# A change to a kernel

A Trainium2 kernel in Tile. Each change is traced through the code before it is run; then its result is given, and at the end why.

## The inputs

From the reference program:

~~~python
D_MODEL = 1024
BATCH = 1
SEQ = 512
DEPTH = 1
N_HEADS = 16
HEAD_DIM = 64
N_KV = 4
GROUP = N_HEADS // N_KV
ROPE_DIM = HEAD_DIM // 4
ROPE_THETA = 500000.0
CMP_BLOCK = 32
CMP_STRIDE = 16
CMP_HIDDEN = 4 * HEAD_DIM
SEL_BLOCK = 64
SEL_TOPK = 16
WINDOW = 512
Q_BLOCK = 128
CONV_DIM = D_MODEL
CONV_WIDTH = 31
D_FF = ((8 * D_MODEL // 3 + 255) // 256) * 256
EPS = 1e-6
kernel_name = "hybrid_nsa_conformer_gated_block"
SPLIT_SIZES = [N_HEADS * HEAD_DIM] + [N_KV * HEAD_DIM] * 6 + [3 * N_HEADS, CONV_DIM, CONV_DIM, D_MODEL, D_MODEL]
IN_COLS = sum(SPLIT_SIZES)
_first_inputs = setup_inputs
_narrow_inputs = setup_inputs
~~~

The reference program's inputs, by name, type and shape:

~~~text
x: float32 [1, 512, 1024]
positions: int32 [1, 512]
norm_mix_g: float32 [1024]
w_in: float32 [1024, 6704]
cmp_k_pos: float32 [32, 64]
cmp_k_w1: float32 [2048, 256]
cmp_k_w2: float32 [256, 64]
cmp_v_pos: float32 [32, 64]
cmp_v_w1: float32 [2048, 256]
cmp_v_w2: float32 [256, 64]
conv_w: float32 [31, 1, 1024]
conv_b: float32 [1024]
conv_norm_g: float32 [1024]
conv_norm_b: float32 [1024]
w_conv_out: float32 [1024, 1024]
b_conv_out: float32 [1024]
w_out: float32 [1024, 1024]
norm_ffn_g: float32 [1024]
w_ffn_gate: float32 [1024, 2816]
w_ffn_up: float32 [1024, 2816]
w_ffn_down: float32 [2816, 1024]
norm_final_g: float32 [1024]
~~~

## The kernel

This version passes the check below.

~~~python
import math
from contextlib import ExitStack
import concourse.bass as bass
import concourse.tile as tile
from concourse import mybir
from concourse._compat import with_exitstack
from concourse.masks import make_identity
F32 = mybir.dt.float32
F32R = mybir.dt.float32r
BF = mybir.dt.bfloat16
I32 = mybir.dt.int32
AF = mybir.ActivationFunctionType
OP = mybir.AluOpType
AX = mybir.AxisListType
PSUM = bass.MemoryType.PSUM
D = 1024
S = 512
KT = D // 128
NT = S // 128
DFF = 2816
FT = DFF // 128
TAPS = 31
NCMP = 32
THETA = 500000.0
EPS = 1e-6
NEG = -1e30
TWO_PI = 2.0 * math.pi
C_Q, C_KC, C_VC, C_KS, C_VS, C_KW, C_VW = 0, 1024, 1280, 1536, 1792, 2048, 2304
C_GN, C_UA, C_UB, C_GA, C_GC = 2560, 2608, 3632, 4656, 5680
@with_exitstack
def hybrid_block(
    ctx: ExitStack,
    tc: tile.TileContext,
    x, positions, norm_mix_g, w_in,
    cmp_k_pos, cmp_k_w1, cmp_k_w2, cmp_v_pos, cmp_v_w1, cmp_v_w2,
    conv_w, conv_b, conv_norm_g, conv_norm_b, w_conv_out, b_conv_out,
    w_out, norm_ffn_g, w_ffn_gate, w_ffn_up, w_ffn_down, norm_final_g,
    out,
):
    nc = tc.nc
    x2 = x.rearrange("b s d -> (b s) d")
    o2 = out.rearrange("b s d -> (b s) d")
    cp = ctx.enter_context(tc.tile_pool(name="const", bufs=1))
    wp = ctx.enter_context(tc.tile_pool(name="weights", bufs=6))
    rp = ctx.enter_context(tc.tile_pool(name="res", bufs=2, side="right"))
    apstack = ExitStack()
    ap = apstack.enter_context(tc.tile_pool(name="acts", bufs=16, side="right"))
    psum_a = ExitStack()
    ps = psum_a.enter_context(tc.tile_pool(name="ps", bufs=1, space=PSUM))
    bstack = ExitStack()
    bp = bstack.enter_context(tc.tile_pool(name="mid", bufs=8))
    kp = bstack.enter_context(tc.tile_pool(name="keys", bufs=4))
    astack = ExitStack()
    pa = astack.enter_context(tc.tile_pool(name="att", bufs=1))
    def acts(name, dt=F32):
        return ap.tile([128, S], dt, name=name, tag="A")
    def mid(name, tag="Z"):
        return bp.tile([128, 544 if tag == "Z" else S], F32, name=name, tag=tag)
    phase = {"early": True, "n": 0, "lo_dve": False, "fine": False}
    def dense(name):
        tag = "dense"
        if phase["early"] and phase["lo_dve"]:
            phase["n"] += 1
            tag = ("sc", "dense")[phase["n"] % 2]
        return ps.tile([128, 512], F32, name=name, tag=tag, bufs=2 if tag == "dense" else 3)
    def scp(name):
        return ps.tile([128, 512], F32, name=name, tag="sc", bufs=3)
    def trp(name):
        return ps.tile([128, 512], F32, name=name, tag="tr", bufs=2)
    idn = cp.tile([128, 128], F32, name="idn")
    make_identity(nc, idn)
    idb = cp.tile([128, 128], BF, name="idb")
    nc.vector.tensor_copy(idb, idn)
    ones = cp.tile([128, 128], F32, name="ones")
    nc.vector.memset(ones, 1.0 / D)
    half = cp.tile([128, 4], F32, name="half")
    nc.vector.memset(half, -0.5)
    epsc = cp.tile([128, 1], F32, name="epsc")
    nc.vector.memset(epsc, EPS)
    def rstd_of(ss, n):
        r = cp.tile([128, n], F32, name="rstd", tag="rstd", bufs=4)
        nc.vector.tensor_scalar(r, ss, 1.0 / D, EPS, op0=OP.mult, op1=OP.add)
        nc.gpsimd.tensor_tensor(r, r, half[:, :n], op=OP.pow)
        return r
    warm = cp.tile([128, 1], F32, name="warm")
    nc.scalar.activation(warm, epsc, AF.Square)
    hs = [pa.tile([128, 1056], F32, name=f"x{t}", tag="S4", bufs=4) for t in range(NT)]
    def load_x(t):
        nc.sync.dma_start(hs[t][:, :D], x2[t * 128:(t + 1) * 128, :])
    WG = 2
    def wload_raw(src, k0, nk, c0, ncol):
        pieces = []
        for a in range(0, nk, WG):
            n = min(WG, nk - a)
            raw = wp.tile([128, WG, 256], F32, name="wr", tag="wr", bufs=6)
            r0 = (k0 + a) * 128
            nc.sync.dma_start(raw[:, :n, :ncol],
                              src[r0:r0 + n * 128, c0:c0 + ncol].rearrange("(k p) n -> p k n", p=128))
            pieces.append((raw, n))
        return pieces
    def wload(src, k0, nk, c0, ncol, pieces=None, on_dve=None, tile=None):
        on_dve = phase["lo_dve"] if on_dve is None else on_dve
        eng = nc.vector if on_dve else nc.gpsimd
        tile = tile or (lambda name: wp.tile([128, WG, 256], F32R, name=name, tag=name))
        res = []
        for raw, n in pieces or wload_raw(src, k0, nk, c0, ncol):
            hi, lo = tile("wh"), tile("wl")
            st = n if phase["early"] else min(n, 2)
            for a in range(0, n, st):
                sl = slice(a, min(a + st, n))
                nc.scalar.copy(hi[:, sl, :ncol], raw[:, sl, :ncol])
                eng.tensor_sub(lo[:, sl, :ncol], raw[:, sl, :ncol], hi[:, sl, :ncol].bitcast(F32))
            res += [(hi[:, j, :], lo[:, j, :]) for j in range(n)]
        return res
    def wload_wide(src, k, c0, ncol=512):
        wide = [wp.tile([128, WG, 256], dt, name=n, tag=n, bufs=6 if n == "wr" else None)
                .rearrange("p a b -> p (a b)") for n, dt in (("wr", F32), ("wh", F32R), ("wl", F32R))]
        raw, hi, lo = (w[:, :ncol] for w in wide)
        nc.sync.dma_start(raw, src[k * 128:(k + 1) * 128, c0:c0 + ncol])
        nc.scalar.copy(hi, raw)
        (nc.vector if phase["lo_dve"] else nc.gpsimd).tensor_sub(lo, raw, hi.bitcast(F32))
        return hi, lo
    load_x(0)
    load_x(1)
    raw0 = [wload_raw(w_in, 4 * kh, 4, C_UB, 256) for kh in range(2)]
    load_x(2)
    load_x(3)
    vst = pa.tile([48, 128], F32, name="vst", tag="pt", bufs=5)
    vecs = [norm_mix_g, conv_b, conv_norm_g, conv_norm_b, b_conv_out, norm_ffn_g]
    for i, v in enumerate(vecs):
        nc.scalar.dma_start(vst[8 * i:8 * i + 8, :], v.rearrange("(a p) -> a p", p=128))
    pv0 = trp("tvec")
    nc.tensor.transpose(pv0[:, :48], vst, idn[:48, :48])
    vec = cp.tile([128, 6, 8], F32, name="vec")
    nc.vector.tensor_copy(vec.rearrange("p a b -> p (a b)"), pv0[:, :48])
    g_mix, cb, lng, lnb, bco, g_ffn = (vec[:, i, :] for i in range(6))
    hT_hi = [acts(f"hThi{k}", F32R) for k in range(KT)]
    hT_lo = [acts(f"hTlo{k}", F32R) for k in range(KT)]
    ws0 = []
    def norm_x(ts):
        rs = []
        for t in ts:
            ss = cp.tile([128, 1], F32, name="ss", tag="ss", bufs=4)
            sq = pa.tile([128, D], BF, name="xsq", tag="pt", bufs=5)
            nc.scalar.activation(sq, hs[t][:, :D], AF.Square, accum_out=ss)
            rs.append(rstd_of(ss, 1))
        for j in range(2):
            for t, r in zip(ts, rs):
                h = hs[t][:, 512 * j:512 * j + 512]
                last = nc.vector.tensor_scalar(h, h, r, None, op0=OP.mult)
        return last.ins
    for th in range(2):
        if th == 0:
            scaled = norm_x((0, 1))
        else:
            with tc.issue_after(evac.ins):
                norm_x((2, 3))
        hsl = slice(256 * th, 256 * th + 256)
        for k in range(KT):
            p = trp("hT")
            for j in range(2):
                nc.tensor.transpose(p[:, j * 128:(j + 1) * 128], hs[2 * th + j][:, k * 128:(k + 1) * 128], idn)
            ev = nc.scalar.activation(hT_hi[k][:, hsl], p[:, :256], AF.Copy, scale=g_mix[:, k:k + 1])
            if k == 1:
                evac = ev
            nc.vector.scalar_tensor_tensor(hT_lo[k][:, hsl], p[:, :256], g_mix[:, k:k + 1],
                                           hT_hi[k][:, hsl].bitcast(F32), op0=OP.mult, op1=OP.subtract)
            if th == 0 and k in (1, 4):
                with tc.issue_after(scaled):
                    ws0.append(wload(None, 0, 4, 0, 256, pieces=raw0[len(ws0)], on_dve=True))
    pst = cp.tile([4, 128], I32, name="pst")
    nc.sync.dma_start(pst, positions.rearrange("b (a p) -> (b a) p", p=128))
    cst = pa.tile([124, 2, 128], F32, name="cst", tag="pt", bufs=5)
    nc.sync.dma_start(
        cst, conv_w.rearrange("j o (a p) -> (j o a) p", p=128).rearrange("(u r) p -> r u p", r=124))
    def mm3(o, lh, ll, rh, rl, first, last):
        nc.tensor.matmul(o, lh, rh, start=first, stop=False, skip_group_check=True)
        nc.tensor.matmul(o, lh, rl, start=False, stop=False, skip_group_check=True)
        nc.tensor.matmul(o, ll, rh, start=False, stop=last, skip_group_check=True)
    def chan_g(src, c0, act_hi, act_lo, evac, ncol=256, halves=((0, S),), ws=None):
        nm_ = (ncol + 127) // 128
        given, ws = ws, ws or []
        def part(p, m, kh, kk, n0=0, n1=S):
            wh, wl = ws[kh][kk]
            w = min(128, ncol - 128 * m)
            sl = slice(128 * m, 128 * m + w)
            k = 4 * kh + kk
            mm3(p[:w, n0:n1], wh[:, sl], wl[:, sl], act_hi[k][:, n0:n1], act_lo[k][:, n0:n1],
                k == 0, k == KT - 1)
        fine = phase["fine"]
        if fine:
            ws.append(wload(src, 0, 4, c0, ncol))
            yield 0
        p = [dense("pch") for _ in range(nm_)]
        for n0, n1 in halves:
            for kh in range(2):
                if not fine and not given and n0 == 0:
                    ws.append(wload(src, 4 * kh, 4, c0, ncol))
                for m in range(nm_):
                    if fine and m == 0 and kh == 0:
                        ws.append(wload(src, 4, 4, c0, ncol))
                    for kk in range(4):
                        part(p[m], m, kh, kk, n0, n1)
                        if fine and kk < 3:
                            yield 640
                    if kh and n1 == S:
                        evac(m, p[m])
                    if fine:
                        yield 640
                if not fine:
                    yield 0
    def tok_g(src, c0, act_hi, act_lo, evac, tts=(0, 1, 2, 3)):
        nu = len(tts) // 2
        ws = []
        def part(p, u, kh, j, kk):
            wh, wl = ws[kh][kk]
            t = tts[2 * u + j]
            sl = slice(128 * t, 128 * t + 128)
            k = 4 * kh + kk
            mm3(p[:, 256 * j:256 * j + 256], act_hi[k][:, sl], act_lo[k][:, sl], wh, wl,
                k == 0 and j == 0, k == KT - 1)
        fine = phase["fine"]
        if fine:
            ws.append(wload(src, 0, 4, c0, 256))
            yield 0
        p = [dense("ptk") for _ in range(nu)]
        for kh in range(2):
            if not fine:
                ws.append(wload(src, 4 * kh, 4, c0, 256))
            elif kh == 0:
                ws.append(wload(src, 4, 4, c0, 256))
            for u in range(nu):
                for j in range(2):
                    for kk in range(4):
                        part(p[u], u, kh, j, kk)
                        if fine and kk % 2 and (kk, j) != (3, 1):
                            yield 640
                if kh:
                    evac(tts[2 * u], p[u].rearrange("p (j c) -> p j c", j=2))
                if fine:
                    yield 640
            if not fine:
                yield 0
    def chan(*a, **k):
        for _ in chan_g(*a, **k):
            pass
    def tok(*a, **k):
        for _ in tok_g(*a, **k):
            pass
    pc0 = trp("tcw")
    for u in range(2):
        nc.tensor.transpose(pc0[:, u * 124:(u + 1) * 124], cst[:, u, :], idn[:124, :124])
    cw = cp.tile([128, TAPS, 8], F32, name="cw")
    nc.vector.tensor_scalar(cw.rearrange("p a b -> p (a b)"), pc0[:, :248], 0.5, None, op0=OP.mult)
    psf = cp.tile([4, 128], F32, name="psf")
    nc.vector.tensor_copy(psf, pst)
    pp0 = trp("tpos")
    nc.tensor.transpose(pp0[:, :4], psf, idn[:4, :4])
    post = cp.tile([128, NT], F32, name="post")
    nc.vector.tensor_copy(post, pp0[:, :4])
    inv = cp.tile([128, 8], F32, name="inv")
    for i in range(8):
        nc.vector.memset(inv[:, i:i + 1], float(THETA ** (-(2.0 * i) / 16.0)))
    ang = cp.tile([128, NT, 8], F32, name="ang")
    nc.vector.tensor_tensor(ang, post[:, :, None].to_broadcast([128, NT, 8]),
                            inv[:, None, :].to_broadcast([128, NT, 8]), op=OP.mult)
    MAGIC = 12582912.0
    kq = cp.tile([128, NT, 8], F32, name="kq")
    nc.vector.tensor_scalar(kq, ang, 1.0 / TWO_PI, None, op0=OP.mult)
    nc.vector.tensor_scalar(kq, kq, MAGIC, None, op0=OP.add)
    nc.vector.tensor_scalar(kq, kq, MAGIC, None, op0=OP.subtract)
    rest = TWO_PI
    for bits in (7, 15, 24, None):
        if bits is None:
            part = rest
        else:
            q = 2.0 ** (bits - 3)
            part = math.floor(rest * q) / q if bits < 24 else math.floor(rest * 2.0 ** 23) / 2.0 ** 23
        rest -= part
        nc.vector.scalar_tensor_tensor(ang, kq, -part, ang, op0=OP.mult, op1=OP.add)
    nc.vector.tensor_scalar(ang, ang, 3.1415925, -3.1415925, op0=OP.min, op1=OP.max)
    mdiag = cp.tile([128, 288], BF, name="mdiag")
    nc.gpsimd.memset(mdiag, 0.0)
    for b in range(2):
        v = mdiag[:, 160 * b:160 * b + 128]
        nc.gpsimd.affine_select(out=v, in_=v, pattern=[[-1, 128]], compare_op=OP.is_ge, fill=NEG,
                                base=0, channel_multiplier=1)
    mcmp = []
    for i in range(NT):
        m = mdiag[:, 128:160] if i == 0 else cp.tile([128, NCMP], BF, name=f"mcmp{i}")
        if i:
            nc.gpsimd.memset(m, 0.0)
        nc.gpsimd.affine_select(out=m, in_=m, pattern=[[-16, NCMP]], compare_op=OP.is_ge, fill=NEG,
                                base=128 * i - 31, channel_multiplier=1)
        mcmp.append(m)
    valid = cp.tile([128, 1], F32, name="valid")
    nc.gpsimd.memset(valid, 1.0)
    nc.gpsimd.affine_select(out=valid, in_=valid, pattern=[[0, 1]], compare_op=OP.is_ge, fill=0.0,
                            base=-31, channel_multiplier=1)
    zs = [mid("z") for _ in range(8)]
    z_done = [None]
    def ub_g(c, **kw):
        def ev(m, p):
            z = zs[2 * c + m]
            nc.vector.memset(z[:, 0:TAPS - 1], 0.0)
            z_done[0] = nc.scalar.activation(z[:, TAPS - 1:TAPS - 1 + S], p, AF.Tanh, scale=0.5).ins
        return chan_g(w_in, C_UB + 256 * c, hT_hi, hT_lo, ev, **kw)
    def ua_g(c):
        def ev(m, p):
            z = zs[2 * c + m][:, TAPS - 1:TAPS - 1 + S]
            nc.vector.scalar_tensor_tensor(z, z, 1.0, p, op0=OP.add, op1=OP.mult)
        return chan_g(w_in, C_UA + 256 * c, hT_hi, hT_lo, ev)
    def run_all(*gens):
        gens = list(gens)
        while gens:
            for g_ in list(gens):
                if next(g_, gens) is gens:
                    gens.remove(g_)
    run_all(ub_g(0, halves=((0, 256), (256, S)), ws=ws0))
    sn = cp.tile([128, NT, 8], F32, name="sn")
    cs = cp.tile([128, NT, 8], F32, name="cs")
    with tc.issue_after(z_done[0]):
        nc.scalar.activation(sn, ang, AF.Sin)
        nc.scalar.activation(cs, ang, AF.Sin, scale=0.5)
    nc.vector.tensor_mul(cs, cs, cs)
    nc.vector.tensor_scalar(cs, cs, -2.0, 1.0, op0=OP.mult, op1=OP.add)
    cos2 = cp.tile([128, NT, 2, 8], F32, name="cos2")
    nc.vector.tensor_copy(cos2, cs[:, :, None, :].to_broadcast([128, NT, 2, 8]))
    nsn = cp.tile([128, NT, 8], F32, name="nsn")
    nc.vector.tensor_scalar(nsn, sn, -1.0, None, op0=OP.mult)
    rope = (cos2.rearrange("p t a b -> p t (a b)"), nsn, sn)
    run_all(ua_g(0))
    for c in range(1, 3):
        run_all(ub_g(c))
        run_all(ua_g(c))
    gate = cp.tile([128, NT, 48], F32, name="gate")
    def rope_rows(p, u, nh, dst):
        c2, ns, sp = rope
        pv = p.rearrange("p j (h d) -> p j h d", d=64)
        tb = lambda a, n: a[:, u:u + 2, None, :].to_broadcast([128, 2, nh, n])
        A = pa.tile([128, 2, nh, 16], F32, name="ropeA", tag="ropeA", bufs=1)
        B = pa.tile([128, 2, nh, 16], F32, name="ropeB", tag="ropeB", bufs=1)
        nc.vector.tensor_tensor(A, pv[:, :, :, 0:16], tb(c2, 16), op=OP.mult)
        nc.vector.tensor_tensor(B[:, :, :, 0:8], pv[:, :, :, 8:16], tb(ns, 8), op=OP.mult)
        nc.vector.tensor_tensor(B[:, :, :, 8:16], pv[:, :, :, 0:8], tb(sp, 8), op=OP.mult)
        dst(A, B)
    ktile = [kp.tile([128, 1056], F32R, name=f"kst{g}", tag="K") for g in range(4)]
    def key_blk(j, b):
        o = 544 + 128 * j if b else 128 * (3 - j)
        return slice(o, o + 128)
    def roped_tokens(c0, evT):
        tiles = []
        def ev(u, p):
            kd = pa.tile([128, 2, 4, 64], F32, name="kd", tag="pt", bufs=5)
            nc.scalar.copy(kd[:, :, :, 16:64], p.rearrange("p j (h d) -> p j h d", d=64)[:, :, :, 16:64])
            def dst(A, B):
                nc.vector.tensor_add(kd[:, :, :, 0:16], A, B)
            rope_rows(p, u, 4, dst)
            tiles.append(kd)
        yield from tok_g(w_in, c0, hT_hi, hT_lo, ev)
        for gp in range(2):
            q = trp("tk")
            for t in range(NT):
                src = tiles[t // 2][:, t % 2, 2 * gp:2 * gp + 2, :].rearrange("p g d -> p (g d)")
                nc.tensor.transpose(q[:, 128 * t:128 * t + 128], src, idn)
            evT(gp, q)
    def cmp_raw(c0, roped):
        raw = [pa.tile([128, S], F32, name="kcraw", tag="q", bufs=8) for _ in range(2)]
        def evT(gp, q):
            for gg in range(2):
                v = q[64 * gg:64 * gg + 64, :].rearrange("p (u a) -> p a u", a=2)
                for a in range(2):
                    nc.scalar.copy(raw[gp][64 * a:64 * a + 64, 256 * gg:256 * gg + 256], v[:, a, :])
        if roped:
            run_all(roped_tokens(c0, evT))
            return raw
        tiles = []
        def ev(u, p):
            kd = pa.tile([128, 2, 4, 64], F32, name="kd", tag="pt", bufs=5)
            nc.scalar.copy(kd.rearrange("p j h d -> p j (h d)"), p)
            tiles.append(kd)
        tok(w_in, c0, hT_hi, hT_lo, ev)
        for gp in range(2):
            q = trp("tv")
            for t in range(NT):
                src = tiles[t // 2][:, t % 2, 2 * gp:2 * gp + 2, :].rearrange("p g d -> p (g d)")
                nc.tensor.transpose(q[:, 128 * t:128 * t + 128], src, idn)
            evT(gp, q)
        return raw
    def cmp_prep(raw, pos, w2):
        pstg = pa.tile([16, 128], F32, name="pstg", tag="pstg", bufs=1)
        nc.scalar.dma_start(pstg, pos.rearrange("(j a) d -> j (a d)", a=2))
        pp = trp("tposc")
        nc.tensor.transpose(pp[:, :16], pstg, idn[:16, :16])
        pt = pa.tile([128, 16], F32, name="cpos", tag="cpos", bufs=1)
        nc.vector.tensor_copy(pt, pp[:, :16])
        w2t = pa.tile([128, 2, 64], F32, name="w2t", tag="w2t", bufs=1)
        nc.scalar.dma_start(w2t, w2.rearrange("(k p) n -> p k n", p=128))
        parts = []
        for ab in range(2):
            tmp = rp.tile([128, 1024], F32, name="kctmp", tag="qd")
            hi = pa.tile([128, 1056], F32R, name="kchi", tag="S4", bufs=4)
            lo = pa.tile([128, 1056], F32R, name="kclo", tag="S4", bufs=4)
            for gp in range(2):
                nc.vector.tensor_tensor(tmp[:, 512 * gp:512 * gp + 512].rearrange("p (n j) -> p n j", j=8),
                                        raw[gp].rearrange("p (n j) -> p n j", j=8),
                                        pt[:, None, 8 * ab:8 * ab + 8].to_broadcast([128, 64, 8]), op=OP.add)
            nc.scalar.copy(hi[:, :1024], tmp)
            nc.vector.tensor_sub(lo[:, :1024], tmp, hi[:, :1024].bitcast(F32))
            if ab:
                nc.vector.memset(hi[:, 1024:1032].bitcast(F32), 0.0)
                nc.vector.memset(lo[:, 1024:1032].bitcast(F32), 0.0)
            parts.append((hi, lo))
        return parts, w2t
    def cmp_mlp(prep, w1, res):
        parts, w2t = prep
        hp = ps.tile([128, 512], F32, name="phid", tag="pv", bufs=1)
        for ab in range(2):
            hi, lo = parts[ab]
            for q4 in range(2):
                ws = wload(w1, 8 * ab + 4 * q4, 4, 0, 256)
                for kk in range(4):
                    j = 4 * q4 + kk
                    o = j + 8 * ab
                    mm3(hp[:, :256], hi[:, o:o + 1017:8], lo[:, o:o + 1017:8], *ws[kk],
                        ab == 0 and j == 0, ab == 1 and j == 7)
                yield
        hid = pa.tile([128, 256], F32, name="hid", tag="pt", bufs=5)
        nc.scalar.activation(hid, hp[:, :256], AF.Silu)
        res.extend((hid, w2t))
    def hid_T(hid):
        tp = trp("thid")
        for kk in range(2):
            nc.tensor.transpose(tp[:, 128 * kk:128 * kk + 128], hid[:, 128 * kk:128 * kk + 128], idn)
        return tp
    def fin_k(hid, w2t):
        tp = hid_T(hid)
        hT = pa.tile([128, 2, 128], F32, name="hTk", tag="pt", bufs=5)
        nc.vector.tensor_copy(hT.rearrange("p a b -> p (a b)"), tp[:, :256])
        o = trp("pkc")
        for kk in range(2):
            nc.tensor.matmul(o[:64, :128], w2t[:, kk, :], hT[:, kk, :], start=(kk == 0), stop=(kk == 1))
        for g in range(4):
            sl = slice(32 * g, 32 * g + 32)
            nc.scalar.copy(ktile[g][0:64, 512:544], o[:64, sl])
            nc.vector.tensor_sub(ktile[g][64:128, 512:544], o[:64, sl], ktile[g][0:64, 512:544].bitcast(F32))
    vcmp = pa.tile([128, 4, 128], F32R, name="vcmp")
    nc.gpsimd.memset(vcmp.bitcast(F32), 0.0)
    def fin_v(hid, w2t):
        tp = hid_T(hid)
        hT = pa.tile([128, 2, 4, 2, 32], F32, name="hTv", tag="pt", bufs=5)
        tv = tp[:, :256].rearrange("p (k g n) -> p k g n", k=2, g=4)
        for kk in range(2):
            nc.vector.tensor_copy(hT[:, kk], tv[:, kk, :, None, :].to_broadcast([128, 4, 2, 32]))
        o = trp("pvc")
        for g in range(4):
            for kk in range(2):
                nc.tensor.matmul(o[:64, 64 * g:64 * g + 64], hT[:, kk, g].rearrange("p a n -> p (a n)"),
                                 w2t[:, kk, :], start=(kk == 0), stop=(kk == 1))
        ov = o[:64, :256].rearrange("p (g d) -> p g d", d=64)
        nc.scalar.copy(vcmp[0:64, :, 0:64], ov)
        nc.vector.tensor_sub(vcmp[0:64, :, 64:128], ov, vcmp[0:64, :, 0:64].bitcast(F32))
    def keys(c0, b):
        def evT(gp, q):
            for gg in range(2):
                r = slice(64 * gg, 64 * gg + 64)
                r2 = slice(64 - 64 * gg, 128 - 64 * gg)
                K = ktile[2 * gp + gg]
                if b:
                    nc.scalar.copy(K[r, 544:1056], q[r, :])
                    nc.vector.tensor_sub(K[r2, 544:1056], q[r, :], K[r, 544:1056].bitcast(F32))
                else:
                    for j in range(NT):
                        js = slice(128 * j, 128 * j + 128)
                        kb = key_blk(j, 0)
                        nc.scalar.copy(K[r, kb], q[r, js])
                        nc.vector.tensor_sub(K[r2, kb], q[r, js], K[r, kb].bitcast(F32))
        return roped_tokens(c0, evT)
    def values(c0, b):
        vt = pa.tile([128, NT, 4, 2, 64], F32R, name=f"v{b}")
        def ev(u, p):
            for j in range(p.shape[1]):
                pj = p[:, j, :].rearrange("p (g d) -> p g d", d=64)
                nc.scalar.copy(vt[:, u + j, :, 0, :], pj)
                nc.vector.tensor_sub(vt[:, u + j, :, 1, :], pj, vt[:, u + j, :, 0, :].bitcast(F32))
        vals.append(vt)
        if not b:
            return tok_g(w_in, c0, hT_hi, hT_lo, ev)
        return values_gates(ev)
    def values_gates(ev):
        n = 304
        p = [dense("pvg"), dense("pvg"), ps.tile([128, 512], F32, name="pvg", tag="pv", bufs=1), trp("pvg")]
        ws = []
        def part(t, k):
            sl = slice(128 * t, 128 * t + 128)
            mm3(p[t][:, :n], hT_hi[k][:, sl], hT_lo[k][:, sl], *ws[k], k == 0, k == KT - 1)
        for k in range(4):
            ws.append(wload_wide(w_in, k, C_VW, n))
            for t in range(NT):
                part(t, k)
        yield
        for k in range(4, KT):
            ws.append(wload_wide(w_in, k, C_VW, n))
        for t in range(NT):
            for k in range(4, KT):
                part(t, k)
            ev(t, p[t][:, None, 0:256])
            nc.scalar.activation(gate[:, t, :], p[t][:, 256:n], AF.Tanh, scale=0.5)
        nc.vector.tensor_scalar(gate, gate, 0.5, 0.5, op0=OP.mult, op1=OP.add)
        nc.vector.tensor_scalar(gate[:, 0, 0:16], gate[:, 0, 0:16], valid, None, op0=OP.mult)
        yield
    def query_dense(g, qd):
        def ev(u, p):
            d = rp.tile([128, 2, 4, 2, 64], F32, name="qd", tag="qd")
            pv = p.rearrange("p j (h d) -> p j h d", d=64)
            for j in range(2):
                nc.scalar.activation(d[:, j, :, :, 0:64],
                                     pv[:, j, :, None, 0:64].to_broadcast([128, 4, 2, 64]), AF.Copy,
                                     scale=0.125)
            def dst(A, B, eng=nc.vector):
                for j in range(2):
                    eng.tensor_tensor(d[:, j, :, :, 0:16], A[:, j, :, None, :].to_broadcast([128, 4, 2, 16]),
                                      B[:, j, :, None, :].to_broadcast([128, 4, 2, 16]), op=OP.add)
            c2, ns, sp = rope
            tb = lambda a_, n: a_[:, u:u + 2, None, :].to_broadcast([128, 2, 4, n])
            A = pa.tile([128, 2, 4, 16], F32, name="ropeA", tag="ropeA", bufs=1)
            B = pa.tile([128, 2, 4, 16], F32, name="ropeB", tag="ropeB", bufs=1)
            src = d[:, :, :, 0, :]
            nc.gpsimd.tensor_tensor(A, src[:, :, :, 0:16], tb(c2, 16), op=OP.mult)
            nc.gpsimd.tensor_tensor(B[:, :, :, 0:8], src[:, :, :, 8:16], tb(ns, 8), op=OP.mult)
            nc.gpsimd.tensor_tensor(B[:, :, :, 8:16], src[:, :, :, 0:8], tb(sp, 8), op=OP.mult)
            dst(A, B, nc.gpsimd)
            qd.append(d)
        return tok_g(w_in, C_Q + 256 * g, hT_hi, hT_lo, ev)
    def query_split(qd, pr):
        res = []
        for h in (2 * pr, 2 * pr + 1):
            t4 = trp("tq")
            for t in range(NT):
                nc.tensor.transpose(t4[:, 128 * t:128 * t + 128],
                                    qd[t // 2][:, t % 2, h].rearrange("p a d -> p (a d)"), idn)
            hi = pa.tile([128, S], F32R, name="qhi", tag="q", bufs=8)
            lo = pa.tile([128, S], F32R, name="qlo", tag="q", bufs=8)
            nc.scalar.copy(hi, t4)
            nc.vector.tensor_sub(lo, t4, hi.bitcast(F32))
            res.append((hi, lo))
        return res
    raw_k = cmp_raw(C_KC, True)
    raw_v = cmp_raw(C_VC, False)
    vals = []
    run_all(keys(C_KS, 0))
    prep_k = cmp_prep(raw_k, cmp_k_pos, cmp_k_w2)
    run_all(keys(C_KW, 1))
    hid_k, hid_v = [], []
    mk = cmp_mlp(prep_k, cmp_k_w1, hid_k)
    run_all(mk, values(C_VS, 0))
    prep_v = cmp_prep(raw_v, cmp_v_pos, cmp_v_w2)
    run_all(values(C_VW, 1))
    fin_k(*hid_k)
    qds = {0: []}
    mv = cmp_mlp(prep_v, cmp_v_w1, hid_v)
    run_all(mv, query_dense(0, qds[0]))
    pcs = []
    for j in range(2):
        t_ = pa.tile([128, 256], F32R, name=f"pc{j}")
        nc.gpsimd.memset(t_.bitcast(F32), 0.0)
        pcs.append(t_)
    cnt = [0]
    def unit(g, qs, i, m, pr):
        tsl = slice(128 * i, 128 * i + 128)
        Dn = cp.tile([128, 3, 2], F32, name="Dn", tag="Dn", bufs=3)
        Ps = []
        dg = mdiag[:, 0:128]
        s0, w1 = 128 * (3 - i), 544 + 128 * (i + 1)
        sblk, wblk = key_blk(i, 0), key_blk(i, 1)
        if i == 0:
            banks = [(384, 672, [(384, 672, mdiag)], [(1, 384, 512), (0, 512, 544), (2, 544, 672)])]
        elif i < 3:
            banks = [(s0, 544, [(sblk.start, sblk.stop, dg), (512, 544, mcmp[i])], [(1, s0, 512), (0, 512, 544)]),
                     (544, w1, [(wblk.start, wblk.stop, dg)], [(2, 544, w1)])]
        else:
            banks = [(0, 512, [(0, 128, dg)], [(1, 0, 512)]),
                     (544, 1056, [(wblk.start, wblk.stop, dg)], [(2, 544, 1056)]),
                     (512, 544, [(512, 544, mcmp[i])], [(0, 512, 544)])]
        for hh in range(2):
            qh, ql = qs[hh]
            K = ktile[g]
            nm = cp.tile([128, 3], F32, name="nm", tag="nm", bufs=4)
            P = pa.tile([128, 1056], F32, name="P", tag="S4", bufs=4)
            for (a, e, masks, branches) in banks:
                sc = scp("sc")
                nc.tensor.matmul(sc[:, :e - a], qh[:, tsl], K[:, a:e], start=True, stop=False)
                nc.tensor.matmul(sc[:, :e - a], ql[:, tsl], K[:, a:e], start=False, stop=False)
                for mi, (ma_, me, mt) in enumerate(masks):
                    nc.tensor.matmul(sc[:, ma_ - a:me - a], idb, mt, start=False, stop=(mi == len(masks) - 1))
                for (b, ba, be) in branches:
                    nc.vector.tensor_reduce(out=nm[:, b:b + 1], in_=sc[:, ba - a:be - a], axis=AX.X, op=OP.max,
                                            negate=True)
                for (b, ba, be) in branches:
                    nc.scalar.activation(P[:, ba:be], sc[:, ba - a:be - a], AF.Exp, bias=nm[:, b:b + 1],
                                         accum_out=Dn[:, b, hh:hh + 1])
                if (a, e) == banks[-1][:2]:
                    Ps.append(P)
                if (hh, a, e) != (1,) + banks[-1][:2]:
                    yield
        R = cp.tile([128, 3, 2], F32, name="R", tag="R", bufs=3)
        nc.vector.reciprocal(R.rearrange("p a b -> p (a b)"), Dn.rearrange("p a b -> p (a b)"))
        h0 = 4 * g + 2 * pr
        gv = gate[:, i, :].rearrange("p (b h) -> p b h", b=3)[:, :, h0:h0 + 2]
        nc.vector.tensor_mul(R, R, gv)
        for hh in range(2):
            P = Ps[hh]
            for (b, ba, be) in ((1, s0, 512), (2, 544, w1), (0, 512, 544)):
                if b:
                    nc.scalar.activation(P[:, ba:be], P[:, ba:be], AF.Copy, scale=R[:, b, hh:hh + 1])
                else:
                    nc.vector.tensor_scalar(P[:, ba:be], P[:, ba:be], R[:, b, hh:hh + 1], None, op0=OP.mult)
        yield "scored"
        pv = ps.tile([128, 256], F32, name="pv", tag="pv", bufs=1)
        def spread(j):
            t4 = trp("tP")
            for b in range(2):
                for hh in range(2):
                    nc.tensor.transpose(t4[:, 256 * b + 128 * hh:256 * b + 128 * hh + 128], Ps[hh][:, key_blk(j, b)], idn)
            ph = pa.tile([128, S], F32R, name="pth", tag="pt", bufs=5)
            pl = pa.tile([128, S], F32R, name="ptl", tag="pt", bufs=5)
            nc.scalar.copy(ph, t4)
            nc.vector.tensor_sub(pl, t4, ph.bitcast(F32))
            return ph, pl
        def spread_c():
            t4 = trp("tPc")
            for hh in range(2):
                nc.tensor.transpose(t4[:32, 128 * hh:128 * hh + 128], Ps[hh][:, 512:544], idn)
            pc = pcs[cnt[0] % 2]
            cnt[0] += 1
            nc.scalar.copy(pc[0:32, :], t4[:32, :256])
            nc.vector.tensor_sub(pc[32:64, :], t4[:32, :256], pc[0:32, :].bitcast(F32))
            return pc
        pp = spread(0)
        yield
        for j in range(i + 1):
            ph, pl = pp
            pp = spread(j + 1) if j < i else spread_c()
            for b in range(2):
                lh = vals[b][:, j, g].rearrange("p a d -> p (a d)")
                nc.tensor.matmul(pv, lh, ph[:, 256 * b:256 * b + 256], start=(j == 0 and b == 0), stop=False)
                nc.tensor.matmul(pv, lh, pl[:, 256 * b:256 * b + 256], start=False, stop=False)
            yield
        pc = pp
        nc.tensor.matmul(pv, vcmp[:, g, :], pc, start=False, stop=True)
        att = pa.tile([128, 128], F32, name="att", tag="att", bufs=2)
        tmp = pa.tile([64, 256], F32, name="pvt", tag="pvt", bufs=1)
        nc.scalar.copy(tmp, pv[64:128, :])
        for hh in range(2):
            nc.vector.tensor_add(att[64 * hh:64 * hh + 64, :], pv[0:64, 128 * hh:128 * hh + 128],
                                 tmp[:, 128 * hh:128 * hh + 128])
        if 8 * g + 4 * pr + i >= 16:
            nc.vector.scalar_tensor_tensor(m[:, tsl], m[:, tsl], 1.0, att, op0=OP.add, op1=OP.mult)
        else:
            nc.gpsimd.tensor_mul(m[:, tsl], m[:, tsl], att)
            nc.gpsimd.tensor_add(m[:, tsl], m[:, tsl], att)
    def tanh_tiles(c0, dst):
        def ev(m, p):
            nc.scalar.activation(dst[m], p, AF.Tanh, scale=0.5)
        return chan_g(w_in, c0, hT_hi, hT_lo, ev)
    cts = [None] * 8
    def conv_pair(c0, step=TAPS):
        for c in (c0, c0 + 1):
            cts[c] = mid(f"ct{c}", "C")
        acc = [scp("cacc") for _ in range(2)] if c0 < 6 else cts[6:8]
        for j in range(TAPS):
            if j and j % step == 0:
                yield
            for c in (c0, c0 + 1):
                z, a = zs[c], acc[c - c0]
                if j == 0:
                    nc.scalar.activation(a, z[:, 0:S], AF.Identity, scale=cw[:, 0, c:c + 1], bias=cb[:, c:c + 1])
                else:
                    nc.vector.scalar_tensor_tensor(cts[c] if j == TAPS - 1 else a, z[:, j:j + S], cw[:, j, c:c + 1],
                                                   a, op0=OP.mult, op1=OP.add)
    norm = {}
    stages = [14, 16, 17, 20, 21]
    def conv_norm(stage):
        cc = [c[:, :S] for c in cts]
        if stage == 0:
            acc = pa.tile([128, S], F32, name="acc", tag="acc", bufs=1)
            nc.gpsimd.tensor_add(acc, cc[0], cc[1])
            for c in range(2, 8):
                nc.gpsimd.tensor_add(acc, acc, cc[c])
            norm["sum"] = acc
        elif stage == 1:
            p = trp("pstat")
            nc.tensor.matmul(p, ones, norm["sum"], start=True, stop=True)
            mean = pa.tile([128, S], F32, name="mean", tag="acc", bufs=1)
            nc.scalar.copy(mean, p)
            for c in range(8):
                nc.vector.tensor_sub(cc[c], cc[c], mean)
        elif stage == 2:
            acc = pa.tile([128, S], F32, name="acc2", tag="acc", bufs=1)
            nc.scalar.activation(acc, cc[0], AF.Square)
            for c in range(1, 8):
                sq = pa.tile([128, S], F32, name="sq", tag="pt", bufs=5)
                nc.scalar.activation(sq, cc[c], AF.Square)
                nc.gpsimd.tensor_add(acc, acc, sq)
            norm["sum"] = acc
        elif stage == 3:
            p = trp("pvar")
            nc.tensor.matmul(p, ones, norm["sum"], start=True, stop=True)
            rs = pa.tile([128, S], F32, name="rs", tag="acc", bufs=1)
            nc.scalar.activation(rs, p, AF.Sqrt, bias=epsc)
            nc.vector.reciprocal(rs, rs)
            norm["rs"] = rs
        elif stage == 4:
            for c in range(8):
                nc.vector.tensor_mul(cc[c], cc[c], norm["rs"])
            for c in range(8):
                nc.scalar.activation(cc[c], cc[c], AF.Silu, scale=lng[:, c:c + 1], bias=lnb[:, c:c + 1])
    ma, gcs = [], []
    phase["early"] = False
    def gc_g(dst):
        n = len(gcs)
        gcs.extend(dst)
        def ev(m, p):
            nc.scalar.activation(dst[m], p, AF.Tanh, scale=0.5)
            nc.scalar.activation(dst[m], dst[m], AF.Copy, bias=1.0)
        return chan_g(w_in, C_GC + 128 * n, hT_hi, hT_lo, ev)
    def gc_key():
        kt_ = kp.tile([128, 1056], F32, name="gc", tag="K")
        return gc_g([kt_[:, 0:512], kt_[:, 512:1024]])
    def ga_g(g):
        gts[g] = [mid("gt") for _ in range(2)]
        return tanh_tiles(C_GA + 256 * g, [t_[:, :S] for t_ in gts[g]])
    y_hi, y_lo = [], []
    def y_split():
        for c in range(8):
            cc = cts[c][:, :S]
            hi, lo = acts(f"yh{c}", F32R), acts(f"yl{c}", F32R)
            nc.scalar.copy(hi, cc)
            nc.vector.tensor_sub(lo, cc, hi.bitcast(F32))
            y_hi.append(hi)
            y_lo.append(lo)
    def conv_out_g(c):
        def ev(m, p):
            ch = 2 * c + m
            cv = cts[ch][:, :S]
            nc.vector.scalar_tensor_tensor(cv, p, bco[:, ch:ch + 1], gcs[ch], op0=OP.add, op1=OP.mult)
        return chan_g(w_conv_out, 256 * c, y_hi, y_lo, ev)
    m_hi, m_lo = [None] * 8, [None] * 8
    def merge(ch, halves=(0, 1)):
        if m_hi[ch] is None:
            m_hi[ch], m_lo[ch] = acts(f"mhi{ch}", F32R), acts(f"mlo{ch}", F32R)
        sl = slice(256 * halves[0], 256 * halves[-1] + 256)
        cv = cts[ch][:, sl]
        nc.vector.tensor_add(cv, cv, ma[ch][:, sl])
        nc.scalar.copy(m_hi[ch][:, sl], cv)
        nc.vector.tensor_sub(m_lo[ch][:, sl], cv, m_hi[ch][:, sl].bitcast(F32))
    x1 = [None] * NT
    def load_x1(t, pool, tag):
        x1[t] = pool.tile([128, D], F32, name=f"x1_{t}", tag=tag, bufs=2)
        nc.sync.dma_start(x1[t], x2[t * 128:(t + 1) * 128, :])
    def w_out_g(th, c):
        fine = phase["fine"]
        ws = [wload_wide(w_out, k, 512 * c) for k in range(4)]
        yield 0
        p = [dense("ptk") for _ in range(2)]
        for kh in range(2):
            if kh == 0:
                ws += [wload_wide(w_out, k, 512 * c) for k in range(4, KT)]
            for j in range(2):
                t = 2 * th + j
                sl = slice(128 * t, 128 * t + 128)
                for kk in range(4):
                    k = 4 * kh + kk
                    mm3(p[j], m_hi[k][:, sl], m_lo[k][:, sl], *ws[k], k == 0, k == KT - 1)
                    if fine and (kk, kh) != (3, 1):
                        yield 640
                if kh:
                    xs = x1[t][:, 512 * c:512 * c + 512]
                    nc.vector.scalar_tensor_tensor(xs, p[j], 0.5, xs, op0=OP.mult, op1=OP.add)
                    if fine:
                        yield 640
    gts = {}
    run_all(conv_pair(0))
    run_all(ga_g(0))
    qs = {(0, 0): query_split(qds[0], 0)}
    fin_v(*hid_v)
    qs[0, 1] = query_split(qds[0], 1)
    run_all(conv_pair(2), conv_pair(4))
    last_conv = None
    work = []
    debt = [0.0]
    def fill(ns):
        debt[0] += ns
        while work and debt[0] > 0:
            c = next(work[0], None)
            if c is None:
                work.pop(0)
            elif c:
                debt[0] -= c
    def fill_until(gen):
        while gen in work:
            c = next(work[0], None)
            if c is None:
                work.pop(0)
            elif c:
                debt[0] -= c
    def mixed(a, na, b, nb):
        steps = [((2 * k + 1) * nb, a) for k in range(na)] + [((2 * k + 1) * na, b) for k in range(nb)]
        return [g_ for _, g_ in sorted(steps, key=lambda s: s[0])]
    phase["fine"] = True
    pend = iter(())
    need = []
    for n in range(32):
        g, pr, i = n // 8, n // 4 % 2, n % 4
        if n % 8 == 0:
            for g_ in need:
                fill_until(g_)
            if g < 3:
                qds[g + 1] = []
                need = [query_dense(g + 1, qds[g + 1]), ga_g(g + 1)]
                work += ([ub_g(3), ua_g(3)] if g == 0 else []) + need
            if g == 0:
                gx = bp.tile([128, 1024], F32, name="gx", tag="gx", bufs=1)
                work.append(gc_g([gx[:, 0:512], gx[:, 512:1024]]))
            else:
                work.append(gc_key())
            if g:
                qs[g, 0] = query_split(qds[g], 0)
        if i == 0:
            ma.append(gts[g][pr])
        cur = unit(g, qs[g, pr], i, ma[-1], pr)
        na, nc_ = (2, 4, 4, 6)[i], ((n - 1) % 4 + 3 if n else 0)
        f = 520 if n < 24 else 800
        for gen in mixed(cur, na, pend, nc_):
            next(gen, None)
            fill(f)
        pend = cur
        if n == 24:
            fill_until(work[-1] if work else None)
            y_split()
            work += [conv_out_g(c) for c in range(4)]
        if n == 25:
            qs[3, 1] = query_split(qds[3], 1)
            for t in range(2):
                load_x1(t, rp, "qd")
        elif g and n % 8 == 1:
            qs[g, 1] = query_split(qds[g], 1)
        if n == 29:
            while work:
                fill_until(work[-1])
            for ch in range(7):
                merge(ch)
        if n == 30:
            merge(7, (0,))
            phase["lo_dve"] = True
            work += [w_out_g(0, c) for c in range(2)]
        if n >= 6:
            if n == 6:
                last_conv = conv_pair(6, 4)
            next(last_conv, None)
        if n in stages:
            conv_norm(stages.index(n))
    for _ in pend:
        fill(800)
    while work:
        fill_until(work[-1])
    phase["fine"] = False
    merge(7, (1,))
    astack.close()
    bstack.close()
    phase["lo_dve"] = True
    phase["early"] = True
    hp = ctx.enter_context(tc.tile_pool(name="hid", bufs=16))
    for t in range(2, NT):
        load_x1(t, hp, "x1")
    h2_hi = [hp.tile([128, S], F32R, name=f"h2hi{k}", tag="H") for k in range(KT)]
    h2_lo = [hp.tile([128, S], F32R, name=f"h2lo{k}", tag="H") for k in range(KT)]
    def h2_norm(th, hh):
        for t, h in zip((2 * th, 2 * th + 1), hh):
            ss = cp.tile([128, 1], F32, name="ss", tag="ss", bufs=4)
            nc.scalar.activation(h, x1[t], AF.Square, accum_out=ss)
            r = rstd_of(ss, 1)
            nc.vector.tensor_scalar(h, x1[t], r, None, op0=OP.mult)
    def h2_T(th, hh):
        for k in range(KT):
            p = trp("th2")
            for j in range(2):
                nc.tensor.transpose(p[:, 128 * j:128 * j + 128], hh[j][:, 128 * k:128 * k + 128], idn)
            sl = slice(256 * th, 256 * th + 256)
            nc.scalar.activation(h2_hi[k][:, sl], p[:, :256], AF.Copy, scale=g_ffn[:, k:k + 1])
            nc.vector.scalar_tensor_tensor(h2_lo[k][:, sl], p[:, :256], g_ffn[:, k:k + 1],
                                           h2_hi[k][:, sl].bitcast(F32), op0=OP.mult, op1=OP.subtract)
    hh = [hp.tile([128, D], F32, name="h2", tag="h2", bufs=2) for j in range(2)]
    h2_norm(0, hh)
    run_all(w_out_g(1, 0))
    h2_T(0, hh)
    run_all(w_out_g(1, 1))
    apstack.close()
    fp = ctx.enter_context(tc.tile_pool(name="ffn", bufs=1))
    a_hi = [fp.tile([128, S], F32R, name=f"ahi{f}") for f in range(FT)]
    a_lo = [fp.tile([128, S], F32R, name=f"alo{f}") for f in range(FT)]
    hh = [hp.tile([128, D], F32, name="h2", tag="h2", bufs=2) for j in range(2)]
    h2_norm(1, hh)
    gfin = fp.tile([128, D], F32, name="gfin")
    nc.gpsimd.dma_start(gfin, norm_final_g[None, :].to_broadcast([128, D]))
    def ffn_chunk(c, n0, n1):
        sgs = []
        def ev_g(m, p):
            s_ = fp.tile([128, S], F32, name="sil", tag="sil", bufs=3)
            nc.scalar.activation(s_[:, n0:n1], p[:, n0:n1], AF.Silu)
            sgs.append(s_)
        def ev_u(m, p):
            f = 2 * c + m
            s_ = sgs[m][:, n0:n1]
            nc.vector.tensor_mul(s_, p[:, n0:n1], s_)
            nc.scalar.copy(a_hi[f][:, n0:n1], s_)
            nc.vector.tensor_sub(a_lo[f][:, n0:n1], s_, a_hi[f][:, n0:n1].bitcast(F32))
        for src, ev in ((w_ffn_gate, ev_g), (w_ffn_up, ev_u)):
            p = [dense("pf") for _ in range(2)]
            for kh in range(2):
                ws = wload(src, 4 * kh, 4, 256 * c, 256)
                for m in range(2):
                    for kk in range(4):
                        k = 4 * kh + kk
                        sl = slice(128 * m, 128 * m + 128)
                        mm3(p[m][:, n0:n1], ws[kk][0][:, sl], ws[kk][1][:, sl], h2_hi[k][:, n0:n1], h2_lo[k][:, n0:n1],
                            k == 0, k == KT - 1)
                    if kh:
                        ev(m, p[m])
    ffn_chunk(0, 0, 256)
    h2_T(1, hh)
    ffn_chunk(0, 256, 512)
    for c in range(1, DFF // 256):
        ffn_chunk(c, 0, 512)
    sums = fp.tile([128, NT, 3], F32, name="sums")
    def out_piece(t, j, c0, c1, o):
        xs = x1[t][:, c0:c1]
        nc.vector.tensor_add(xs, o, xs)
        sq = fp.tile([128, 512], BF, name="sqf", tag="sqf", bufs=2)
        nc.scalar.activation(sq[:, :c1 - c0], xs, AF.Square, accum_out=sums[:, t, j:j + 1])
    pd = [dense("pd") for _ in range(NT)]
    for k in range(FT):
        wh, wl = wload_wide(w_ffn_down, k, 0)
        for t in range(NT):
            sl = slice(128 * t, 128 * t + 128)
            mm3(pd[t], a_hi[k][:, sl], a_lo[k][:, sl], wh, wl, k == 0, k == FT - 1)
    for t in range(NT):
        out_piece(t, 0, 0, 512, pd[t])
    pd = [dense("pd") for _ in range(2)]
    for k0 in range(0, FT, 4):
        nk = min(4, FT - k0)
        ws = wload(w_ffn_down, k0, nk, 512, 256)
        for t in range(NT):
            o = pd[t // 2][:, 256 * (t % 2):256 * (t % 2) + 256]
            sl = slice(128 * t, 128 * t + 128)
            for kk in range(nk):
                k = k0 + kk
                mm3(o, a_hi[k][:, sl], a_lo[k][:, sl], *ws[kk],
                    k == 0 and t % 2 == 0, k == FT - 1)
    for t in range(NT):
        out_piece(t, 1, 512, 768, pd[t // 2][:, 256 * (t % 2):256 * (t % 2) + 256])
    nw = 6 * WG
    wk = wload(w_ffn_down, 0, nw, 768, 256)
    for k0 in range(nw, FT, WG):
        wk += wload(w_ffn_down, k0, min(WG, FT - k0), 768, 256, tile=lambda name: hp.tile(
            [128, S], F32R, name=name, tag="H").rearrange("p (k n) -> p k n", k=2))
    s01 = fp.tile([128, NT], F32, name="s01")
    for t in range(NT):
        nc.vector.tensor_tensor(s01[:, t:t + 1], sums[:, t, 0:1], sums[:, t, 1:2], op=OP.add)
        nc.vector.tensor_scalar(s01[:, t:t + 1], s01[:, t:t + 1], 1.0 / D, EPS, op0=OP.mult, op1=OP.add)
        nc.vector.tensor_mul(x1[t][:, 0:768], x1[t][:, 0:768], gfin[:, 0:768])
    for t in range(NT):
        o = dense("pd")[:, :256]
        sl = slice(128 * t, 128 * t + 128)
        for k in range(FT):
            mm3(o, a_hi[k][:, sl], a_lo[k][:, sl], wk[k][0], wk[k][1], k == 0, k == FT - 1)
        out_piece(t, 2, 768, 1024, o)
        r = cp.tile([128, 1], F32, name="rstd", tag="rstd", bufs=4)
        nc.vector.tensor_scalar(r, sums[:, t, 2:3], 1.0 / D, s01[:, t:t + 1], op0=OP.mult, op1=OP.add)
        nc.gpsimd.tensor_tensor(r, r, half[:, :1], op=OP.pow)
        xt, rows = x1[t], slice(t * 128, (t + 1) * 128)
        nc.vector.tensor_scalar(xt[:, 0:512], xt[:, 0:512], r, None, op0=OP.mult)
        nc.sync.dma_start(o2[rows, 0:512], xt[:, 0:512])
        nc.scalar.activation(xt[:, 512:768], xt[:, 512:768], AF.Copy, scale=r)
        nc.vector.scalar_tensor_tensor(xt[:, 768:1024], xt[:, 768:1024], r, gfin[:, 768:1024],
                                       op0=OP.mult, op1=OP.mult)
        nc.sync.dma_start(o2[rows, 512:1024], xt[:, 512:1024])
    psum_a.close()
_INS = ['x', 'positions', 'norm_mix_g', 'w_in', 'cmp_k_pos', 'cmp_k_w1', 'cmp_k_w2', 'cmp_v_pos', 'cmp_v_w1',
        'cmp_v_w2', 'conv_w', 'conv_b', 'conv_norm_g', 'conv_norm_b', 'w_conv_out', 'b_conv_out', 'w_out',
        'norm_ffn_g', 'w_ffn_gate', 'w_ffn_up', 'w_ffn_down', 'norm_final_g']
_OUTS = [((1, 512, 1024), 'float32')]
def kernel(**inputs):
    import numpy as _np
    import concourse.bacc as _bacc
    from concourse.bass_utils import run_bass_kernel_spmd as _run
    nc = _bacc.Bacc("TRN2", target_bir_lowering=False, num_devices=1)
    arrays, args = {}, []
    for name in _INS:
        a = _np.ascontiguousarray(_np.asarray(inputs[name]))
        arrays[f"in_{name}_dram"] = a
        args.append(nc.dram_tensor(f"in_{name}_dram", a.shape, mybir.dt.from_np(a.dtype), kind="ExternalInput").ap())
    for i, (shape, dtype) in enumerate(_OUTS):
        dt = mybir.dt.from_np(_np.dtype(dtype))
        args.append(nc.dram_tensor(f"out_{i}_dram", shape, dt, kind="ExternalOutput").ap())
    with tile.TileContext(nc) as tc:
        hybrid_block(tc, *args)
    r = _run(nc, [arrays], core_ids=[0])
    return r.results[0]["out_0_dram"]
~~~

## The check

Each version is built for the chip and then run in the instruction-level simulator with its race detector on. The run must end, and the outputs must be finite and agree with the reference within bounds. A version can fail by a data race, a semaphore race, a deadlock, NaN or inf, wrong values, a read of memory that it has not written, or a refusal by the build. The simulator fills memory that was never written with NaN and refuses most reads of bytes that still belong to an earlier tile. Tile gives a tile its slot at its first write; tiles of one tag take their slots in the order in which the code first writes them, while other ready work may be reordered; a deadlock over slots is found when the kernel is built.

## Change 1, to the kernel above

~~~diff
--- before.py
+++ after.py
@@ -1,3 +1,4 @@
+import itertools
 import math
 from contextlib import ExitStack
 import concourse.bass as bass
@@ -62,9 +63,9 @@
         if phase["early"] and phase["lo_dve"]:
             phase["n"] += 1
             tag = ("sc", "dense")[phase["n"] % 2]
-        return ps.tile([128, 512], F32, name=name, tag=tag, bufs=2 if tag == "dense" else 3)
+        return ps.tile([128, 512], F32, name=name, tag=tag, bufs=2)
     def scp(name):
-        return ps.tile([128, 512], F32, name=name, tag="sc", bufs=3)
+        return ps.tile([128, 512], F32, name=name, tag="sc", bufs=2)
     def trp(name):
         return ps.tile([128, 512], F32, name=name, tag="tr", bufs=2)
     idn = cp.tile([128, 128], F32, name="idn")
@@ -664,20 +665,20 @@
             nc.scalar.activation(dst[m], p, AF.Tanh, scale=0.5)
         return chan_g(w_in, c0, hT_hi, hT_lo, ev)
     cts = [None] * 8
-    def conv_pair(c0, step=TAPS):
-        for c in (c0, c0 + 1):
+    def conv_taps(chans):
+        acc = {}
+        for k, c in enumerate(chans):
             cts[c] = mid(f"ct{c}", "C")
-        acc = [scp("cacc") for _ in range(2)] if c0 < 6 else cts[6:8]
+            acc[c] = ps.tile([128, 512], F32, name="cacc", tag="cv", bufs=1) if k == 0 else scp("cacc")
         for j in range(TAPS):
-            if j and j % step == 0:
-                yield
-            for c in (c0, c0 + 1):
-                z, a = zs[c], acc[c - c0]
+            for c in chans:
+                z, a = zs[c], acc[c]
                 if j == 0:
                     nc.scalar.activation(a, z[:, 0:S], AF.Identity, scale=cw[:, 0, c:c + 1], bias=cb[:, c:c + 1])
                 else:
                     nc.vector.scalar_tensor_tensor(cts[c] if j == TAPS - 1 else a, z[:, j:j + S], cw[:, j, c:c + 1],
                                                    a, op0=OP.mult, op1=OP.add)
+                yield 0
     norm = {}
     stages = [14, 16, 17, 20, 21]
     def conv_norm(stage):
@@ -780,13 +781,13 @@
                     if fine:
                         yield 640
     gts = {}
-    run_all(conv_pair(0))
+    run_all(conv_taps((0, 1)))
     run_all(ga_g(0))
     qs = {(0, 0): query_split(qds[0], 0)}
     fin_v(*hid_v)
     qs[0, 1] = query_split(qds[0], 1)
-    run_all(conv_pair(2), conv_pair(4))
-    last_conv = None
+    run_all(conv_taps((2, 3)))
+    taps = itertools.chain(*(conv_taps((c,)) for c in range(4, 8)))
     work = []
     debt = [0.0]
     def fill(ns):
@@ -833,6 +834,7 @@
         f = 520 if n < 24 else 800
         for gen in mixed(cur, na, pend, nc_):
             next(gen, None)
+            next(taps, None)
             fill(f)
         pend = cur
         if n == 24:
@@ -854,10 +856,6 @@
             merge(7, (0,))
             phase["lo_dve"] = True
             work += [w_out_g(0, c) for c in range(2)]
-        if n >= 6:
-            if n == 6:
-                last_conv = conv_pair(6, 4)
-            next(last_conv, None)
         if n in stages:
             conv_norm(stages.index(n))
     for _ in pend:
~~~

### Trace

1. The diff, hunk by hunk.
 - `import itertools` is added at the top.
 - `dense` and `scp`: PSUM tag `sc` goes from 3 bufs to 2.
 - `conv_pair` becomes `conv_taps(chans)`. The first channel accumulates in the new PSUM tag `cv` (bufs=1) and a second one in `sc`. There is a `yield 0` after every tap. Channels 6 and 7 no longer accumulate in `cts`.
 - Before the unit loop: `conv_taps((0, 1))` and `conv_taps((2, 3))` run whole, and `taps` chains channels 4, 5, 6, 7 singly.
 - In the unit loop, `next(taps, None)` is called once per step of `mixed`.
 - The block `if n >= 6` with `last_conv` is removed.

2. PSUM space. Before, `dense` 2 + `sc` 3 + `tr` 2 + `pv` 1 = 8 banks. After, `dense` 2 + `sc` 2 + `tr` 2 + `pv` 1 + `cv` 1 = 8. Each tile of 512 fp32 is 2 KiB, one bank, and the Trainium skill's PSUM page gives 8 banks per partition. The space is exactly filled and fits.

3. Can two `sc` slots starve the users of that tag? A unit's `sc` tile is written by matmuls, read by reductions and activations of the same bank entry, and is then dead before the next `scp`. In `conv_taps((0, 1))` channel 1 holds one `sc` slot for 31 taps and no other `sc` tile is written in between; `(2, 3)` behaves alike. At the tail, `dense` alternates `sc` and `dense`: the four `pd` tiles take 2 + 2, which matches 2 + 2 bufs. The following two `pd` tiles wait only for `out_piece` reads that come earlier in the code. No cycle appears.

4. The `cv` tag with one slot. Channel 0's accumulator is last read at j=30 by the op that writes `cts[0]`. Channel 2's first write at j=0 comes later in code. In the chain, channel 5 starts only after channel 4's 31st tap. At most one `cv` tile is live at a time, so the order closes.

5. Operands. For j>0, `scalar_tensor_tensor` reads z from SBUF and `a` from PSUM, and writes `a` in fp32, or `cts[c]` in SBUF at j=30. That is one PSUM tensor input and a 4-byte PSUM write, both legal for VectorE. For j=0 ScalarE writes fp32 to PSUM, also legal.

6. Who writes `zs[6]` and `zs[7]` before the chain reads them? They come from `ub_g(3)` and `ua_g(3)`, which enter `work` at n=0. The chain reaches channel 6 at call 63. Calls per n are na + nc_, with na = (2,4,4,6)[i] and nc_ = (n-1)%4+3, or 0 at n=0:
 - n=0: 2 + 0 = 2
 - n=1: 4 + 3 = 7, total 9
 - n=2: 4 + 4 = 8, total 17
 - n=3: 6 + 5 = 11, total 28
 - n=4: 2 + 6 = 8, total 36
 - n=5: 7, total 43; n=6: 8, total 51; n=7: 11, total 62.
 Call 63 is thus the first step of n=8. At the head of n=8, `for g_ in need: fill_until(g_)` drains `work[0]` repeatedly until the `need` generators are gone, and `ub_g(3)` and `ua_g(3)` stand ahead of them. Both z tiles are complete by then, so this read is covered.

7. Does the chain finish before `conv_norm` consumes the channels? `stages = [14, 16, 17, 20, 21]` is unchanged. Each channel yields 31 times, and `itertools.chain` passes to the next generator without spending a call, so call k performs tap k exactly. All four channels need 4 × 31 = 124 calls. Continuing the count:
 - n=8: 8, total 70
 - n=9: 7, total 77
 - n=10: 8, total 85
 - n=11: 11, total 96
 - n=12: 8, total 104
 - n=13: 7, total 111
 - n=14: 4 + 4 = 8, total 119.
 After the step loop of n=14, 119 taps are issued. Channels 4, 5 and 6 took 93, so channel 7 has had 26 taps, j=0 to j=25.

8. What does `cts[7]` hold then? `cts[c] = mid(f"ct{c}", "C")` ran at call 94, so the name is bound to a tile object and Python raises nothing. The first write to it is `cts[c] if j == TAPS - 1 else a`, at j=30, call 124. That call comes in n=15, its fifth step. Until then the partial sum is in the `cv` bank and not in `cts[7]`.

9. Stage 0 runs at the end of n=14: `if n in stages: conv_norm(stages.index(n))`. Its loop `for c in range(2, 8): nc.gpsimd.tensor_add(acc, acc, cc[c])` reads `cc[7]`, which is `cts[7][:, :S]`. No earlier instruction in code has written a byte of that tile. Tag `C` has 8 bufs in `bp` and exactly eight tiles, so no earlier tile of that tag leaves finite data in the slot either.

10. Could scheduling move the write ahead of the read? The tap at j=30 is traced after the add. The dependency between them is therefore write-after-read, which keeps the write later. No instruction links the read to that future write as its producer. The old code had no such gap: `conv_pair(6, 4)` started at n=6 and yielded at j=4, 8, ..., 28, so seven yields took it to n=13, where the last `next` ran j=28 to 30, before stage 0.

11. The other channels at stage 0: channel 4 ended at call 31 (n=4), channel 5 at call 62 (n=7) and channel 6 at call 93 (n=11). Channels 0 to 3 were complete before the loop. Only channel 7 is short, by five taps. Even with the read tolerated, the mean of stage 1 at n=16 would come from garbage or NaN.

12. Weighing. PSUM space, slot order, operand legality and the z inputs all close. The shortfall of 119 against 124 is fixed by Python counting and holds on every schedule. The first thing met should be the GpSimd add reading the never-written `cts[7]`; NaN or wrong values would only follow from it. The forecast is a read of unwritten memory.

Verdict before the run: it reads memory that it has not written, or goes out of bounds (chance of passing: 3 in 100).

### Result

The version read memory that it had not written, or went out of bounds.

~~~text
RuntimeError: Attempt to read data for sbuf tensor ct7_4007 (id: 601) accessed memory that's uninitialized
~~~

## Trying a fix

Steps 7 to 9 found this fault: `ct7_4007` in the message is the tile bound to `cts[7]`, read by stage 0 at n=14 after 119 of 124 taps. The repair must place stage 0 behind call 124, which now falls in n=15; this one leaves the pacing of `taps` alone.

~~~diff
--- before.py
+++ after.py
@@ -681,5 +681,5 @@
                 yield 0
     norm = {}
-    stages = [14, 16, 17, 20, 21]
+    stages = [15, 16, 17, 20, 21]
     def conv_norm(stage):
         cc = [c[:, :S] for c in cts]
~~~

Unit n=15 makes 6 + 5 = 11 calls, so the total is 130 and tap 124 has written `cts[7]` before stage 0. Stage 1 still follows at n=16, and no buffer is added. The `gt` tiles of g=3 need the slots of `zs[6]` and `zs[7]` only from n=16 on, after their last reads. Two `sc` slots suffice, as each score tile dies before the next yield. A fault hidden until now is the remaining risk, and it looks small. Chance of passing: 93 in 100.

The patched version passed the check.

The run confirms that stage 0 at n=15 finds every channel written. It does not test another order or count of units, and the patched version was not run on a chip. The patch cures the fault and keeps the whole change. It gives up one unit of distance between stage 0 and stage 1. Running `taps` to its end before stage 0 would be another place to mend.

## Why change 1 failed

The rule comes from the code: the write of `cts[7]` at `j == TAPS - 1` is traced after the read, so it can only be ordered behind it. Before the change `conv_pair(6, 4)` finished at n=13, ahead of stage 0. A chip would be harmed (not run): the sum would take whatever SBUF held, and stage 1 would subtract a wrong mean from all eight channels.

The trace in hindsight. The forecast was right. Steps 7 to 9 decided it, and their counts hold when recounted, as do call 94 for binding the tile and the old finish at n=13. The message confirms the tile but does not name the reader. The message comes from the simulator, so the build had already accepted the bank count and the slot order of steps 2 to 4. The patched version passed with those same tags.

To carry over. When work is re-paced into a generator advanced once per loop step, count the calls made by the iteration where a fixed schedule first reads its result, and compare them with the call that holds the final write.
